# A change to a kernel

A Trainium2 kernel in Tile for eight cores. Each change is traced through the code before it is run; then its result is given, and at the end why.

## The inputs

From the reference program:

~~~python
D_MODEL = 1024
BATCH = 1
SEQ = 2048
DEPTH = 1
CHUNK = 64
Q_BLOCK = 2 * CHUNK
CONV_WIDTH = 31
D_CONV = D_MODEL // 2
SB_HEADS = 8
SB_HEAD_DIM = 64
D_SB = SB_HEADS * SB_HEAD_DIM
EPS = 1e-6
IN_SIZES = (2 * D_CONV, D_CONV, D_SB, D_SB, D_SB, D_SB, D_MODEL, D_MODEL)
D_IN = sum(IN_SIZES)
IN_SPLITS = tuple(int(i) for i in np.cumsum(IN_SIZES)[:-1])
kernel_name = "hybrid_conformer_conv_stickbreaking_gated"
_drawn_inputs = setup_float32
def setup_float32(seed: int = 0) -> dict:
    key = jax.random.key(0)
    ks = jax.random.split(key, 16)
    f32 = jnp.float32
    x = jax.random.normal(ks[0], (BATCH, SEQ, D_MODEL), f32)
    c = jax.random.normal(ks[1], (BATCH, D_MODEL), f32)
    w_ada = jax.random.normal(ks[2], (DEPTH, D_MODEL, 3 * D_MODEL), f32) * (0.1 * D_MODEL ** -0.5)
    b_small = 0.02 * jax.random.normal(ks[3], (DEPTH, 3 * D_MODEL), f32)
    b_ada = b_small + jnp.concatenate(
        [jnp.zeros((DEPTH, 2 * D_MODEL), f32), jnp.ones((DEPTH, D_MODEL), f32)], axis=-1)
    norm_g = 1.0 + 0.02 * jax.random.normal(ks[4], (DEPTH, D_MODEL), f32)
    w_in = jax.random.normal(ks[5], (DEPTH, D_MODEL, D_IN), f32) * D_MODEL ** -0.5
    q_gain = 1.0 + 0.02 * jax.random.normal(ks[6], (DEPTH, SB_HEAD_DIM), f32)
    k_gain = 1.0 + 0.02 * jax.random.normal(ks[7], (DEPTH, SB_HEAD_DIM), f32)
    w_dw = jax.random.normal(ks[8], (DEPTH, CONV_WIDTH, D_CONV), f32) * CONV_WIDTH ** -0.5
    b_dw = 0.02 * jax.random.normal(ks[9], (DEPTH, D_CONV), f32)
    ln_g = 1.0 + 0.02 * jax.random.normal(ks[10], (DEPTH, D_CONV), f32)
    ln_b = 0.02 * jax.random.normal(ks[11], (DEPTH, D_CONV), f32)
    w_conv_out = jax.random.normal(ks[12], (DEPTH, D_CONV, D_MODEL), f32) * D_CONV ** -0.5
    w_sb_out = jax.random.normal(ks[13], (DEPTH, D_SB, D_MODEL), f32) * D_SB ** -0.5
    w_out = jax.random.normal(ks[14], (DEPTH, D_MODEL, D_MODEL), f32) * D_MODEL ** -0.5
    return {"x": x, "c": c, "w_ada": w_ada, "b_ada": b_ada, "norm_g": norm_g, "w_in": w_in,
            "q_gain": q_gain, "k_gain": k_gain, "w_dw": w_dw, "b_dw": b_dw, "ln_g": ln_g,
            "ln_b": ln_b, "w_conv_out": w_conv_out, "w_sb_out": w_sb_out, "w_out": w_out}
def setup_float32(seed=0):
    import zlib
    import numpy as np
    out = dict(_drawn_inputs(seed))
    spreads = {}
    factors = {'norm_g': 6.537, 'q_gain': 8.0, 'k_gain': 8.0, 'b_dw': 7.866, 'ln_g': 8.0, 'ln_b': 8.0}
    for name, (base, spread) in spreads.items():
        noise = np.random.default_rng([zlib.crc32(name.encode()), seed]).standard_normal(out[name].shape)
        drawn = base * np.exp(spread * noise) if base else spread * noise
        out[name] = __import__('jax').numpy.asarray(drawn.astype(out[name].dtype))
    for name, factor in factors.items():
        out[name] = (out[name] * factor).astype(out[name].dtype)
    return out
def setup_inputs():
    return {k: jnp.asarray(v).astype(jnp.bfloat16) for k, v in setup_float32(0).items()}
~~~

## The kernel

This version passes the check below.

~~~python
import numpy as np
import ml_dtypes
from contextlib import ExitStack
import concourse.bass as bass
import concourse.tile as tile
from concourse import mybir
from concourse.replica_groups import get_cc_xor_peer_info
BF = mybir.dt.bfloat16
F32 = mybir.dt.float32
ACTF = mybir.ActivationFunctionType
ALU = mybir.AluOpType
AX = mybir.AxisListType
EPS = 1e-6
NC = 8
GROUPS = [list(range(NC))]
def input_shard_spec():
    cores = ("core_a", "core_b", "hbm")
    return {
        "w_ada": (None, None, cores),
        "b_ada": (None, cores),
    }
def _consts():
    eye = np.eye(128, dtype=np.float32)
    rev = eye[::-1].copy()
    a = np.arange(128)
    mask = np.where(a[None, :] > a[:, None], 0.0, -30000.0).astype(np.float32)
    ones = np.full((128, 128), 1.0 / 512, np.float32)
    return np.concatenate([eye, rev, mask, ones], axis=1).astype(ml_dtypes.bfloat16)
def kernel(tc, ins, outs):
    nc = tc.nc
    with ExitStack() as es:
        es.enter_context(tc.manual_schedule())
        _body(tc, nc, es, ins, outs[0])
def _body(tc, nc, es, ins, out):
    PE, ACT, DVE, POOL, SP = nc.tensor, nc.scalar, nc.vector, nc.gpsimd, nc.sync
    x32 = ins["x"][0].rearrange("(n h) d -> n h d", h=32)
    x128 = ins["x"][0].rearrange("(n h) d -> n h d", h=128)
    w_in = ins["w_in"][0].rearrange("(k p) n -> p k n", p=128)
    consts = nc.inline_tensor(_consts(), name="kconsts")
    eyef = nc.inline_tensor(np.eye(24, dtype=np.float32), name="keyef")
    flags = np.ones((NC, 128, 1), np.float32)
    flags[0] = 0.0
    flagt = nc.inline_tensor(flags, name="kflags")
    pw = es.enter_context(tc.sbuf_pool(name="pw", bufs=1))
    mm = es.enter_context(tc.psum_pool(name="mm", bufs=2))
    pa = es.enter_context(tc.sbuf_pool(name="pa", bufs=1))
    early = tc.sbuf_pool(name="early", bufs=1)
    pe_ = early.__enter__()
    p1 = tc.psum_pool(name="p1", bufs=1)
    pp = p1.__enter__()
    def load(dst, src, n=512):
        for c in range(0, src.shape[-1], n):
            SP.dma_start(out=dst[:, c : c + n], in_=src[:, c : c + n])
    cc = pe_.tile([128, 8], BF, name="cc")
    ACT.dma_start(out=cc[:], in_=ins["c"][0].rearrange("(p k) -> p k", k=8))
    wada = pe_.tile([128, 8, 384], BF, name="wada", tag="ws")
    wa = ins["w_ada"][0].rearrange("(p k) n -> p k n", k=8)
    for h in range(2):
        ACT.dma_start(out=wada[:, 4 * h : 4 * h + 4, :], in_=wa[:, 4 * h : 4 * h + 4, :])
    bada = pe_.tile([1, 384], BF, name="bada")
    POOL.dma_start(out=bada[:], in_=ins["b_ada"][:, :])
    kc = pw.tile([128, 512], BF, name="kc")
    POOL.dma_start(out=kc[:], in_=consts[:, :])
    eye = kc[:, 0:128]
    rev = kc[:, 128:256]
    maskb = kc[:, 256:384]
    on512 = kc[:, 384:512]
    ng = pe_.tile([8, 128], BF, name="ng")
    POOL.dma_start(out=ng[:], in_=ins["norm_g"][0].rearrange("(a b) -> a b", b=128))
    ef = pw.tile([24, 24], F32, name="ef")
    POOL.dma_start(out=ef[:], in_=eyef[:, :])
    wdwr = pe_.tile([31, 512], BF, name="wdwr")
    POOL.dma_start(out=wdwr[:], in_=ins["w_dw"][0])
    rows = pe_.tile([14, 128], BF, name="rows")
    POOL.dma_start(out=rows[12:13, 0:64], in_=ins["q_gain"][:, :])
    POOL.dma_start(out=rows[13:14, 0:64], in_=ins["k_gain"][:, :])
    pid = SP.partition_id()
    xt = pw.tile([128, 2, 1024], BF, name="xt")
    SP.dma_start(out=xt[:, 0, :], in_=x128[bass.ds(pid, 1), :, :].rearrange("a p d -> (a p) d"))
    SP.dma_start(out=xt[:, 1, :], in_=x128[bass.ds(pid + 8, 1), :, :].rearrange("a p d -> (a p) d"))
    wqkv = pw.tile([128, 8, 1536], BF, name="wqkv", tag="slotm")
    for k in range(2):
        load(wqkv[:, k, 0:1024], w_in[:, k, 1536:2560])
    epst = pw.tile([128, 1], F32, name="epst")
    DVE.memset(epst[:], EPS)
    mhalf = pw.tile([128, 1], F32, name="mhalf")
    DVE.memset(mhalf[:], -0.5)
    zero = pw.tile([128, 1], F32, name="zero")
    DVE.memset(zero[:], 0.0)
    idle = pw.tile([128, 128], BF, name="idle")
    DVE.memset(idle[:], 0.0)
    def keep_warm(n):
        ps = mm.tile([128, 512], F32, name="warm_ps", tag="mm")
        for i in range(n):
            PE.matmul(ps[:], lhsT=idle[:], rhs=idle[:].unsqueeze(1).broadcast_to([128, 4, 128]), start=i == 0, stop=i == n - 1)
    keep_warm(8)
    ss = pe_.tile([128, 3], F32, name="ss")
    DVE.memset(ss[:], 1024.0)
    csg = pe_.tile([128, 8], F32, name="csg")
    ACT.activation(csg[:], cc[:], ACTF.Sigmoid)
    warm = pe_.tile([128, 1], F32, name="warm")
    ACT.activation(warm[:], epst[:], ACTF.Sqrt)
    cact = pe_.tile([128, 8], BF, name="cact")
    DVE.tensor_mul(cact[:], csg[:], cc[:])
    mod_ps = mm.tile([1, 384], F32, name="mod_ps", tag="mm")
    for k in range(8):
        PE.matmul(mod_ps[:], lhsT=cact[:, k : k + 1], rhs=wada[:, k, :], start=k == 0, stop=k == 7)
    modr = pe_.tile([1, 384], F32, name="modr")
    DVE.tensor_add(modr[:], mod_ps[:], bada[:])
    keep_warm(11)
    mod24 = pw.tile([24, 128], F32, name="mod24")
    with tc.collective(replica_groups=GROUPS, shared_outs=[mod24[:]], sems=1) as col:
        (sem,) = col.sems
        inc = col.remote_dma_broadcast_einops(
            mod24[:],
            modr[:].rearrange("o (j e) -> o j e", e=128),
            remote_sem=sem,
            repeat="R o j e -> S (R j o) e",
        )
        col.wait_inc(sem, inc, acquire=[mod24[:]])
    DVE.tensor_copy(wqkv[0:1, 2:8, 0:1].rearrange("p k o -> p (k o)"), modr[0:1, 0:6])
    for k in range(2, 8):
        load(wqkv[:, k, 0:1024], w_in[:, k, 1536:2560])
    xh = pe_.tile([64, 1024], BF, name="xh")
    SP.dma_start(
        out=xh[0:32, :], in_=x32[bass.ds((pid * 4 + 63) % 64, 1), :, :].rearrange("a p d -> (a p) d")
    )
    SP.dma_start(out=xh[32:64, :], in_=x32[bass.ds(pid * 4 + 31, 1), :, :].rearrange("a p d -> (a p) d"))
    flag = pw.tile([128, 1], F32, name="flag")
    SP.dma_start(out=flag[:], in_=flagt[bass.ds(pid, 1), :, :].rearrange("a p d -> (a p) d"))
    for k in range(8):
        load(wqkv[:, k, 1024:1536], w_in[:, k, 2560:3072])
    wglu = pw.tile([128, 8, 1024], BF, name="wglu", tag="slotg")
    for k in range(8):
        load(wglu[:, k, :], w_in[:, k, 0:1024])
    wgab = pw.tile([128, 8, 1024], BF, name="wgab", tag="sloth")
    wga = wgab[:, :, 0:512]
    wgb = wgab[:, :, 512:1024]
    for k in range(8):
        load(wga[:, k, :], w_in[:, k, 1024:1536])
    for k in range(8):
        load(wgb[:, k, :], w_in[:, k, 3072:3584])
    rcv = pw.tile([128, 8, 4, 128], BF, name="rcv")
    sq = pe_.tile([128, 1024], BF, name="sq")
    rs0 = pe_.tile([128, 3], F32, name="rs0")
    rs = pe_.tile([128, 3], F32, name="rs")
    dhi = pe_.tile([128, 3, 128], BF, name="dhi")
    dlo = pe_.tile([128, 3, 128], BF, name="dlo")
    def scale_diag(a):
        ACT.activation(rs0[:, a : a + 1], ss[:, a : a + 1], ACTF.Sqrt, scale=1.0 / 1024, bias=epst[:])
        DVE.reciprocal(rs[:, a : a + 1], rs0[:, a : a + 1])
        DVE.tensor_scalar(dhi[:, a, :], eye, rs[:, a : a + 1], None, op0=ALU.mult)
        DVE.scalar_tensor_tensor(dlo[:, a, :], eye, rs[:, a : a + 1], dhi[:, a, :], op0=ALU.mult, op1=ALU.subtract)
    sq2 = pe_.tile([128, 1024], BF, name="sq2")
    ACT.activation(sq[:], xt[:, 0, :], ACTF.Square, accum_out=ss[:, 0:1])
    DVE.scalar_tensor_tensor(
        sq2[:], xt[:, 1, :], 1.0, xt[:, 1, :], op0=ALU.mult, op1=ALU.mult, accum_out=ss[:, 1:2]
    )
    scale_diag(0)
    scale_diag(1)
    POOL.dma_start(out=rows[12:13, 64:128], in_=ins["q_gain"][:, :])
    POOL.dma_start(out=rows[13:14, 64:128], in_=ins["k_gain"][:, :])
    POOL.dma_start(out=rows[0:4, :], in_=ins["b_dw"][0].rearrange("(a b) -> a b", b=128))
    POOL.dma_start(out=rows[4:8, :], in_=ins["ln_g"][0].rearrange("(a b) -> a b", b=128))
    POOL.dma_start(out=rows[8:12, :], in_=ins["ln_b"][0].rearrange("(a b) -> a b", b=128))
    POOL.memset(rcv[64:128], 0.0)
    gps = mm.tile([128, 8], BF, name="gps", tag="mm")
    PE.transpose(gps[:], ng[:], eye[0:8, 0:8])
    ngc = pw.tile([128, 8], F32, name="ngc")
    DVE.tensor_copy(ngc[:], gps[:])
    hT = pw.tile([128, 8, 320], BF, name="hT")
    xps = [pp.tile([128, 2, 256], F32, name="xp", tag="x", bufs=4) for _ in range(4)]
    for q in range(4):
        for i in range(2):
            j = 2 * q + i
            for a in range(2):
                o_ = xps[q][:, i, 128 * a : 128 * a + 128]
                lw = xt[:, a, 128 * j : 128 * j + 128]
                PE.matmul(o_, lhsT=lw, rhs=dhi[:, a, :], start=True, stop=False)
                PE.matmul(o_, lhsT=lw, rhs=dlo[:, a, :], start=False, stop=True)
    mps = mm.tile([128, 24], F32, name="mps", tag="mm")
    PE.transpose(mps[:], mod24[:], ef[:])
    keep_warm(4)
    gs = pw.tile([128, 8], F32, name="gs")
    shf = pw.tile([128, 8], F32, name="shf")
    DVE.scalar_tensor_tensor(gs[:], mps[:, 8:16], 1.0, ngc[:], op0=ALU.add, op1=ALU.mult)
    DVE.tensor_copy(shf[:], mps[:, 0:8])
    def modulate(eng, o_, i_, j):
        if eng is DVE:
            DVE.tensor_scalar(o_, i_, gs[:, j : j + 1], shf[:, j : j + 1], op0=ALU.mult, op1=ALU.add)
        else:
            ACT.activation(o_, i_, ACTF.Identity, bias=shf[:, j : j + 1], scale=gs[:, j : j + 1])
    for j in (0, 2, 1, 3, 4, 6, 5, 7):
        modulate(
            (DVE, ACT)[j // 2 % 2],
            hT[:, j, :].rearrange("p (a c) -> p a c", a=2)[:, :, 32:160],
            xps[j // 2][:, j % 2, :].rearrange("p (a c) -> p a c", a=2),
            j,
        )
    ACT.activation(sq[0:64, :], xh[:], ACTF.Square, accum_out=ss[0:64, 2:3])
    scale_diag(2)
    def hrev(j):
        return hT[:, j, :].rearrange("p (a c) -> p a c", a=2)[:, :, 159:31:-1]
    def hone(j, a):
        return hT[:, j, 160 * a + 32 : 160 * a + 160]
    def hfwd(j):
        return hT[:, j, :].rearrange("p (a c) -> p a c", a=2)[:, :, 32:160]
    mhl = pw.tile([128, 128], BF, name="mhl")
    DVE.memset(mhl[:], 0.0)
    DVE.tensor_copy(mhl[0:24, :], mod24[:])
    cols = pw.tile([128, 14], F32, name="cols")
    gain = pw.tile([128, 1], F32, name="gain")
    wdwT = pw.tile([128, 4, 31], F32, name="wdwT")
    wdwB = pw.tile([128, 4, 31], BF, name="wdwB")
    diags = {}
    def small_columns():
        rps = mm.tile([128, 14], BF, name="rps", tag="mm")
        PE.transpose(rps[:], rows[:], eye[0:14, 0:14])
        dps = mm.tile([128, 4, 32], BF, name="dps", tag="mm")
        for t in range(4):
            PE.transpose(dps[:, t, 0:31], wdwr[:, 128 * t : 128 * t + 128], eye[0:31, 0:31])
        DVE.tensor_copy(cols[:], rps[:])
        DVE.tensor_scalar(gain[:], cols[:, 12:13], cols[:, 13:14], 0.125, op0=ALU.mult, op1=ALU.mult)
        DVE.tensor_copy(wdwT[:], dps[:, :, 0:31])
        DVE.tensor_copy(wdwB[:], dps[:, :, 0:31])
    def build_diag(t, a=0, b=31):
        if a == 0:
            diags[t] = pa.tile([128, 31, 128], BF, name="diag", tag="diag", bufs=3)
        POOL.tensor_mul(
            diags[t][:, a:b, :],
            eye.unsqueeze(1).broadcast_to([128, b - a, 128]),
            wdwB[:, t, a:b].unsqueeze(2).broadcast_to([128, b - a, 128]),
        )
    snd = pe_.tile([64, 8, 4, 128], BF, name="snd", tag="ws")
    sndv = pe_.tile([64, 8, 2, 128], BF, name="sndv")
    rcvv = pw.tile([64, 8, 2, 128], BF, name="rcvv")
    def qk_mm(a, i):
        qk = pp.tile([128, 512], F32, name="qk", tag="x", bufs=4)
        for k in range(8):
            PE.matmul(qk[:], lhsT=hone(k, a), rhs=wqkv[:, k, 512 * i : 512 * i + 512], start=k == 0, stop=k == 7)
        sqk = pe_.tile([128, 512], F32, name="sqk", tag="sqk", bufs=2)
        ACT.activation(sqk[:], qk[:], ACTF.Square)
        s8 = pe_.tile([128, 8], F32, name="s8", tag="s8", bufs=2)
        DVE.tensor_reduce(s8[:], sqk[:].rearrange("p (h d) -> p h d", d=64), axis=AX.X, op=ALU.add)
        r8 = pe_.tile([128, 8], F32, name="r8", tag="r8", bufs=2)
        ACT.activation(r8[:], s8[:], ACTF.Sqrt, scale=1.0 / 64, bias=epst[:])
        i8 = pe_.tile([128, 8], F32, name="i8", tag="i8", bufs=2)
        DVE.reciprocal(i8[:], r8[:])
        qn = pe_.tile([128, 8, 64], BF, name="qn", tag="qn", bufs=3)
        DVE.tensor_mul(
            qn[:], qk[:].rearrange("p (h d) -> p h d", d=64), i8[:].unsqueeze(2).broadcast_to([128, 8, 64])
        )
        return qn
    def qk_tr(a, i, qn):
        tq = pp.tile([128, 4, 128], BF, name="tq", tag="t", bufs=2)
        for hp in range(4):
            PE.transpose(tq[:, hp, :], qn[:, 2 * hp : 2 * hp + 2, :].rearrange("p h d -> p (h d)"), rev)
        sv = snd[:, :, 2 * i + a, :].rearrange("p (m b) t -> p m b t", b=2)
        if i == 0:
            DVE.tensor_scalar(sv[:, :, 0, :], tq[0:64], gain[0:64, :], None, op0=ALU.mult)
            ACT.activation(sv[:, :, 1, :], tq[64:128], ACTF.Copy, scale=gain[64:128, :])
        else:
            DVE.tensor_copy(sv[:, :, 0, :], tq[0:64])
            ACT.copy(sv[:, :, 1, :], tq[64:128])
    vp = {}
    def v_half(hp, i):
        if i == 0:
            vp[hp] = mm.tile([128, 2, 256], F32, name="vps", tag="mm")
        vps = vp[hp]
        m = 2 * hp + i
        for k in range(8):
            PE.matmul(
                vps[:, i, :],
                lhsT=wqkv[:, k, 1024 + 128 * m : 1152 + 128 * m],
                rhs=hrev(k),
                start=k == 0,
                stop=k == 7,
            )
        if i == 1:
            sv = sndv[:, 4 * hp : 4 * hp + 4, :, :].rearrange("p (m a) c t -> p m a (c t)", a=2)
            DVE.tensor_copy(sv[:, :, 0, :], vps[0:64])
            ACT.copy(sv[:, :, 1, :], vps[64:128])
    def v_mm(hp):
        v_half(hp, 0)
        v_half(hp, 1)
    def halo_mm():
        hps = [pp.tile([128, 4, 64], F32, name="hps", tag="x", bufs=4) for _ in range(2)]
        for j in range(8):
            lw = xh[:, 128 * j : 128 * j + 128]
            o_ = hps[j // 4][:, j % 4, :]
            PE.matmul(o_, lhsT=lw, rhs=dhi[0:64, 2, 0:64], start=True, stop=False)
            PE.matmul(o_, lhsT=lw, rhs=dlo[0:64, 2, 0:64], start=False, stop=True)
        return hps
    def halo_mod(hps):
        for i in range(4):
            for h in range(2):
                j = 4 * h + i
                halo_o = hT[:, j, :].rearrange("p (a c) -> p a c", a=2)[:, :, 0:32]
                modulate((DVE, ACT)[h], halo_o, hps[h][:, i, :].rearrange("p (a c) -> p a c", a=2), j)
    q0 = qk_mm(0, 0)
    small_columns()
    q1 = qk_mm(0, 1)
    q2 = qk_mm(1, 0)
    hps = halo_mm()
    q3 = qk_mm(1, 1)
    for t in range(2):
        build_diag(t)
    qk_tr(0, 0, q0)
    halo_mod(hps)
    qk_tr(0, 1, q1)
    v_mm(0)
    qk_tr(1, 0, q2)
    v_half(1, 0)
    qk_tr(1, 1, q3)
    v_half(1, 1)
    f2 = "p r c t -> p r (c t)"
    with tc.collective(replica_groups=GROUPS, shared_outs=[rcv[0:64], rcvv[:]], sems=2) as col:
        for d_, s_, sem in ((rcv[0:64], snd[:], col.sems[0]), (rcvv[:], sndv[:], col.sems[1])):
            inc = col.remote_dma_broadcast_einops(
                d_.rearrange(f2), s_.rearrange(f2), remote_sem=sem, rearrange="R p S f -> S p R f"
            )
            col.wait_inc(sem, inc, acquire=[d_])
    wm = pw.tile([128, 2, 8, 1024], BF, name="wm", tag="slotm")
    for c in range(4):
        for k in range(8):
            load(
                wm[:, c // 2, k, 512 * (c % 2) : 512 * (c % 2) + 512],
                w_in[:, k, 3584 + 512 * c : 4096 + 512 * c],
            )
    wco = pw.tile([128, 4, 1024], BF, name="wco")
    for k in range(4):
        load(wco[:, k, :], ins["w_conv_out"][0, 128 * k : 128 * k + 128, :])
    wsb = pw.tile([128, 4, 1024], BF, name="wsb")
    for k in range(4):
        load(wsb[:, k, :], ins["w_sb_out"][0, 128 * k : 128 * k + 128, :])
    p1.__exit__(None, None, None)
    early.__exit__(None, None, None)
    pl = es.enter_context(tc.sbuf_pool(name="pl", bufs=1))
    mm2 = es.enter_context(tc.psum_pool(name="mm2", bufs=1))
    zp = es.enter_context(tc.psum_pool(name="zp", bufs=2))
    tpp = es.enter_context(tc.psum_pool(name="tpp", bufs=2))
    op_ = es.enter_context(tc.psum_pool(name="op", bufs=1))
    turn = [0]
    def bank(shape, name):
        turn[0] = (turn[0] + 1) % 3
        if turn[0] == 2:
            return mm2.tile(shape, F32, name=name, tag="mm2")
        return mm.tile(shape, F32, name=name, tag="mm")
    u = pw.tile([128, 4, 320], BF, name="u")
    ga = pw.tile([128, 4, 256], BF, name="ga")
    gb = pw.tile([64, 8, 256], BF, name="gb")
    sm = pw.tile([128, 16, 256], BF, name="sm")
    yam = sm[:, 0:8, :]
    vsb = pa.tile([128, 16, 64], BF, name="vsb")
    def glu(t):
        b_ps = bank([128, 320], "b_ps")
        for k in range(8):
            PE.matmul(b_ps[:], lhsT=wglu[:, k, 512 + 128 * t : 640 + 128 * t], rhs=hT[:, k, :], start=k == 0, stop=k == 7)
            yield 320
        sg = pw.tile([128, 320], F32, name="sg", tag="sg", bufs=1)
        ACT.activation(sg[:], b_ps[:], ACTF.Sigmoid)
        a_ps = bank([128, 320], "a_ps")
        for k in range(8):
            PE.matmul(a_ps[:], lhsT=wglu[:, k, 128 * t : 128 * t + 128], rhs=hT[:, k, :], start=k == 0, stop=k == 7)
            yield 320
        DVE.tensor_mul(u[:, t, :], a_ps[:], sg[:])
        DVE.tensor_scalar(u[:, t, 0:32], u[:, t, 0:32], flag[:], None, op0=ALU.mult)
    def proj256(ps, w, c0):
        for k in range(8):
            PE.matmul(ps, lhsT=w[:, k, c0 : c0 + 128], rhs=hfwd(k), start=k == 0, stop=k == 7)
            yield 256
    def gate(w, hp, mid=()):
        g_ps = bank([128, 2, 256], "g_ps")
        for i in range(2):
            yield from proj256(g_ps[:, i, :], w, 256 * hp + 128 * i)
            if i == 0:
                for f, t in mid:
                    f(t)
        sg = pw.tile([128, 2, 256], F32, name="sgg", tag="sgg", bufs=1)
        ACT.activation(sg[:], g_ps[:], ACTF.Sigmoid)
        return g_ps, sg
    def gate_a(hp, mid=()):
        g_ps, sg = yield from gate(wga, hp, mid)
        DVE.tensor_mul(ga[:, 2 * hp : 2 * hp + 2, :], g_ps[:], sg[:])
    def half4(ps, w, c0, a, mid=()):
        for i in range(4):
            for k in range(8):
                PE.matmul(
                    ps[:, i, :],
                    lhsT=w[:, k, c0 + 128 * i : c0 + 128 * i + 128],
                    rhs=hone(k, a),
                    start=k == 0,
                    stop=k == 7,
                )
                yield 128
            if i == 1:
                for f, t in mid:
                    f(t)
    def gate_b(a, mid=(), end=()):
        g_ps = bank([128, 4, 128], "g_ps")
        yield from half4(g_ps, wgb, 0, a, mid)
        for f, t in end:
            f(t)
        sg = pw.tile([128, 4, 128], F32, name="sgb", tag="sgg", bufs=1)
        ACT.activation(sg[:], g_ps[:], ACTF.Sigmoid)
        gv = gb[:, :, 128 * a : 128 * a + 128].rearrange("p (m b) t -> p m b t", b=2)
        for b in range(2):
            DVE.tensor_mul(gv[:, :, b, :], g_ps[64 * b : 64 * b + 64], sg[64 * b : 64 * b + 64])
    def mgate_b(q, a, mid=(), end=()):
        m_ps = bank([128, 4, 128], "m_ps")
        yield from half4(m_ps, wm[:, 1], 512 * q, a, mid)
        ACT.activation(sm[:, 8 + 4 * q : 12 + 4 * q, 128 * a : 128 * a + 128], m_ps[:], ACTF.Sigmoid)
        for f, t in end:
            f(t)
    def mgate(hp, mid=(), end=()):
        m_ps = bank([128, 2, 256], "m_ps")
        for i in range(2):
            yield from proj256(m_ps[:, i, :], wm[:, 0], 256 * hp + 128 * i)
            if i == 0:
                for f, t in mid:
                    f(t)
        ACT.activation(sm[:, 2 * hp : 2 * hp + 2, :], m_ps[:], ACTF.Sigmoid)
        for f, t in end:
            f(t)
    uc = pl.tile([128, 4, 256], F32, name="uc")
    ucb = pl.tile([128, 4, 256], BF, name="ucb")
    def conv(t, n=31):
        c_ps = bank([128, 2, 128], "c_ps")
        uv = u[:, t, :].rearrange("p (a c) -> p a c", a=2)
        for j in range(n):
            PE.matmul(c_ps[:], lhsT=diags[t][:, j, :], rhs=uv[:, :, j + 2 : j + 130], start=j == 0, stop=j == n - 1)
            yield 256
        cv = c_ps[:].rearrange("p a c -> p (a c)")
        ACT.activation(uc[:, t, :], cv, ACTF.Identity, bias=cols[:, t : t + 1])
        if n == 31:
            ACT.activation(ucb[:, t, :], cv, ACTF.Identity, bias=cols[:, t : t + 1])
    def conv_dve(t, j0):
        uv = u[:, t, :].rearrange("p (a c) -> p a c", a=2)
        ucv = uc[:, t, :].rearrange("p (a c) -> p a c", a=2)
        for j in range(j0, 31):
            src = uv[:, :, j + 2 : j + 130]
            if j == 0:
                DVE.tensor_scalar(ucv, src, wdwT[:, t, 0:1], cols[:, t : t + 1], op0=ALU.mult, op1=ALU.add)
            else:
                DVE.scalar_tensor_tensor(ucv, src, wdwT[:, t, j : j + 1], ucv, op0=ALU.mult, op1=ALU.add)
            yield
    def conv_round(t):
        ACT.activation(ucb[:, t, :], uc[:, t, :], ACTF.Copy)
    lnt = {}
    lnp = {}
    def ln_mean():
        mean = bank([128, 256], "mean")
        for t in range(4):
            PE.matmul(mean[:], lhsT=on512, rhs=ucb[:, t, :], start=t == 0, stop=t == 3)
            yield 256
        for t in range(4):
            DVE.tensor_sub(uc[:, t, :], uc[:, t, :], mean[:])
    def ln_sq(t):
        if t == 0:
            lnt["xsq"] = pl.tile([128, 4, 256], BF, name="xsq", tag="lnt", bufs=1)
        ACT.activation(lnt["xsq"][:, t, :], uc[:, t, :], ACTF.Square)
    rc = pl.tile([128, 2], F32, name="rc")
    rhl = pl.tile([128, 2, 2], BF, name="rhl")
    def ln_var():
        var = bank([128, 2], "var")
        for a in range(2):
            for t in range(4):
                PE.matmul(
                    var[:, a : a + 1],
                    lhsT=lnt["xsq"][:, t, 128 * a : 128 * a + 128],
                    rhs=on512[:, 0:1],
                    start=t == 0,
                    stop=t == 3,
                )
                yield 64
        DVE.tensor_scalar(rc[:], var[:], EPS, None, op0=ALU.add)
        POOL.tensor_tensor(rc[:], rc[:], mhalf[:].broadcast_to([128, 2]), op=ALU.pow)
        POOL.tensor_copy(rhl[:, 0, :], rc[:])
        POOL.tensor_sub(rhl[:, 1, :], rc[:], rhl[:, 0, :])
    def ln_rstd():
        r1 = bank([128, 256], "r1")
        lnp[0] = r1
        for a in range(2):
            for h in range(2):
                PE.matmul(
                    r1[:, 128 * a : 128 * a + 128],
                    lhsT=rhl[:, h, a : a + 1].broadcast_to([128, 128]),
                    rhs=eye,
                    start=h == 0,
                    stop=h == 1,
                )
                yield 128
    sls = {}
    def ln_a(t):
        DVE.tensor_mul(uc[:, t, :], uc[:, t, :], lnp[0][:])
    def ln_b(t):
        sl = pl.tile([128, 256], F32, name="sl", tag="sl", bufs=4)
        sls[t] = sl
        ACT.activation(sl[:], uc[:, t, :], ACTF.Sigmoid, scale=cols[:, 4 + t : 5 + t], bias=cols[:, 8 + t : 9 + t])
    def ln_c(t):
        if t == 0:
            lnt["u3"] = pl.tile([128, 4, 256], BF, name="u3", tag="lnt", bufs=1)
        u3 = lnt["u3"]
        sl = sls[t]
        DVE.tensor_scalar(
            uc[:, t, :], uc[:, t, :], cols[:, 4 + t : 5 + t], cols[:, 8 + t : 9 + t], op0=ALU.mult, op1=ALU.add
        )
        DVE.tensor_mul(sl[:], sl[:], ga[:, t, :])
        DVE.tensor_mul(u3[:, t, :], uc[:, t, :], sl[:])
    def ya(q, a):
        ts_ = slice(128 * a, 128 * a + 128)
        y_ps = bank([128, 4, 128], "y_ps")
        for i in range(4):
            c0 = 512 * q + 128 * i
            for k in range(4):
                PE.matmul(y_ps[:, i, :], lhsT=wco[:, k, c0 : c0 + 128], rhs=lnt["u3"][:, k, ts_], start=k == 0, stop=k == 3)
                yield 128
        DVE.tensor_mul(yam[:, 4 * q : 4 * q + 4, ts_], y_ps[:], sm[:, 4 * q : 4 * q + 4, ts_])
    wo_ = {}
    def load_wo():
        wo = pw.tile([128, 8, 1024], BF, name="wo", tag="slotg")
        wo_[0] = wo
        for k in range(8):
            load(wo[:, k, :], ins["w_out"][0, 128 * k : 128 * k + 128, :])
    gbc = pl.tile([128, 1024], F32, name="gbc")
    def gate_bc():
        for q in range(2):
            g_ps = bank([128, 512], "gb_ps")
            for i in range(4):
                j = 16 + 4 * q + i
                PE.matmul(
                    g_ps[:, 128 * i : 128 * i + 128],
                    lhsT=eye[:, j : j + 1].broadcast_to([128, 128]),
                    rhs=mhl[:],
                    start=True,
                    stop=True,
                )
                yield 128
            ACT.copy(gbc[:, 512 * q : 512 * q + 512], g_ps[:])
    scaled = []
    def gate_wout(k0, k1):
        scaled.extend(range(k0, k1))
        if len(scaled) == 8:
            done.add("wo")
        for k in range(k0, k1):
            POOL.tensor_mul(wo_[0][:, k, :], wo_[0][:, k, :], gbc[:])
    def kcol(t):
        return rcv[:, t % 8, 2 + t // 8, :]
    def vtrans():
        v_ps = tpp.tile([128, 16, 64], BF, name="v_ps", tag="tp")
        for t in range(16):
            PE.transpose(v_ps[:, t, :], rcvv[:, t % 8, t // 8, :], eye[0:64, 0:64])
        ACT.copy(vsb[:], v_ps[:])
    ostile = pl.tile([64, 2, 8, 128], BF, name="ostile")
    sw = {}
    def keys(t0, n):
        r = t0 % 8
        v = rcv[:, :, 2 + t0 // 8, :]
        return v[:, r : (r - n if r >= n else None) : -1, :]
    def score_chunk(T, c):
        nb = T + 1
        if c == 0:
            s = pa.tile([128, 2049], F32, name="s", tag="s", bufs=2)
            w = pl.tile([128, 2048], BF, name="w", tag="w", bufs=3)
            sw[T] = (s, w)
            POOL.memset(s[:, 0:1], 1.0)
        s, w = sw[T]
        qv = rcv[:, T % 8, T // 8, :]
        n = min(4, nb - c)
        z = zp.tile([128, 4, 128], F32, name="z", tag="z")
        b = 0
        if c == 0:
            PE.matmul(z[:, 0, :], lhsT=eye, rhs=maskb, start=True, stop=False)
            PE.matmul(z[:, 0, :], lhsT=qv, rhs=kcol(T), start=False, stop=True)
            b = 1
        while b < n:
            t0 = T - (c + b)
            m = min(n - b, t0 % 8 + 1)
            PE.matmul(z[:, b : b + m, :], lhsT=qv, rhs=keys(t0, m), start=True, stop=True)
            b += m
        ACT.activation(
            s[:, 1 + 128 * c : 1 + 128 * (c + n)],
            z[:, 0:n, :].rearrange("p b k -> p (b k)"),
            ACTF.Sigmoid,
            scale=-1.0,
        )
    def stick(T, a, b):
        s, w = sw[T]
        init = 1.0 if a == 0 else s[:, a : a + 1]
        DVE.tensor_tensor_scan(
            s[:, 1 + a : 1 + b],
            s[:, 1 + a : 1 + b],
            zero[:].broadcast_to([128, b - a]),
            init,
            op0=ALU.mult,
            op1=ALU.max,
        )
        POOL.tensor_sub(w[:, a:b], s[:, a:b], s[:, 1 + a : 1 + b])
    def first_half(T):
        nb = T + 1
        for c in range(0, nb, 4):
            score_chunk(T, c)
            if c == 4 and nb > 8:
                stick(T, 0, 1024)
            if c + 4 >= nb:
                stick(T, 1024 if nb > 8 else 0, 128 * nb)
            yield
    def second_half(T):
        nb = T + 1
        s, w = sw[T]
        o_ps = op_.tile([128, 64], F32, name="o_ps", tag="o")
        chunks = list(range(0, nb, 8))
        wts = []
        for c in chunks:
            n = min(8, nb - c)
            tp = tpp.tile([128, 1024], BF, name="wt_ps", tag="tp")
            for i in range(n):
                PE.transpose(tp[:, 128 * i : 128 * i + 128], w[:, 128 * (c + i) : 128 * (c + i) + 128], eye)
            wt = pa.tile([128, 1024], BF, name="wt", tag="wt", bufs=2)
            ACT.copy(wt[:, 0 : 128 * n], tp[:, 0 : 128 * n])
            wts.append(wt)
            yield
        for c, wt in zip(chunks, wts):
            for i in range(min(8, nb - c)):
                b = c + i
                PE.matmul(
                    o_ps[:],
                    lhsT=wt[:, 128 * i : 128 * i + 128],
                    rhs=vsb[:, T - b, :],
                    start=b == 0,
                    stop=b == nb - 1,
                )
            if c != chunks[-1]:
                yield
        ob = pa.tile([128, 64], BF, name="ob", tag="ob", bufs=2)
        ACT.copy(ob[:], o_ps[:])
        yield
        ot = op_.tile([64, 128], BF, name="ot", tag="o")
        PE.transpose(ot[:], ob[:], rev)
        ACT.copy(ostile[:, T // 8, T % 8, :], ot[:])
        yield
    small = {}
    S4 = ((3, 0), (2, 513), (0, 898), (1, 1027))
    def first_small():
        s = pa.tile([128, 2049], F32, name="s", tag="s", bufs=2)
        w = pl.tile([128, 2048], BF, name="w", tag="w", bufs=3)
        small["w"] = w
        for T, o in S4:
            POOL.memset(s[:, o : o + 1], 1.0)
        for group in (((3, 0),), ((2, 513), (0, 898)), ((1, 1027),)):
            z = zp.tile([128, 4, 128], F32, name="z", tag="z")
            c = 0
            for T, o in group:
                qv = rcv[:, T, 0, :]
                PE.matmul(z[:, c, :], lhsT=eye, rhs=maskb, start=True, stop=False)
                PE.matmul(z[:, c, :], lhsT=qv, rhs=kcol(T), start=False, stop=True)
                if T:
                    PE.matmul(z[:, c + 1 : c + 1 + T, :], lhsT=qv, rhs=keys(T - 1, T), start=True, stop=True)
                ACT.activation(
                    s[:, o + 1 : o + 129 + 128 * T],
                    z[:, c : c + T + 1, :].rearrange("p b k -> p (b k)"),
                    ACTF.Sigmoid,
                    scale=-1.0,
                )
                c += T + 1
            yield
        for T, o in S4:
            n = 128 * (T + 1)
            DVE.tensor_tensor_scan(
                s[:, o + 1 : o + 1 + n],
                s[:, o + 1 : o + 1 + n],
                zero[:].broadcast_to([128, n]),
                1.0,
                op0=ALU.mult,
                op1=ALU.max,
            )
        POOL.tensor_sub(w[:, 0:1283], s[:, 0:1283], s[:, 1:1284])
        yield
    def second_small():
        w = small["w"]
        blocks = [(T, o, b) for T, o in S4 for b in range(T + 1)]
        wts = []
        for c in (0, 5):
            tp = tpp.tile([128, 1024], BF, name="wt_ps", tag="tp")
            for i, (T, o, b) in enumerate(blocks[c : c + 5]):
                PE.transpose(tp[:, 128 * i : 128 * i + 128], w[:, o + 128 * b : o + 128 * b + 128], eye)
            wt = pa.tile([128, 1024], BF, name="wt", tag="wt", bufs=2)
            ACT.copy(wt[:, 0:640], tp[:, 0:640])
            wts.append(wt)
            yield
        o_ps = op_.tile([128, 4, 64], F32, name="o_ps", tag="o")
        for i, (T, o, b) in enumerate(blocks):
            PE.matmul(
                o_ps[:, T, :],
                lhsT=wts[i // 5][:, 128 * (i % 5) : 128 * (i % 5) + 128],
                rhs=vsb[:, T - b, :],
                start=b == 0,
                stop=b == T,
            )
        ob = pa.tile([128, 4, 64], BF, name="ob4")
        ACT.copy(ob[:], o_ps[:])
        yield
        ot = op_.tile([64, 4, 128], BF, name="ot", tag="o")
        for T in range(4):
            PE.transpose(ot[:, T, :], ob[:, T, :], rev)
        ACT.copy(ostile[:, 0, 0:4, :], ot[:])
        yield
    late = {}
    def open_late():
        t2 = pw.tile([128, 8192], BF, name="late2", tag="sloth")
        late["fall"] = [t2[:], wm[:, 0].rearrange("p k n -> p (k n)")]
        small_ = [pa.tile([128, 3968], BF, name="late", tag="diag", bufs=3) for _ in range(2)]
        late["fin"] = [small_[0][:, 1024 * i : 1024 * i + 1024] for i in range(2)]
        late["yT"] = [small_[1][:, 1024 * i : 1024 * i + 1024].rearrange("p (r d) -> p r d", r=8) for i in range(2)]
        late["orecv"] = [t[0:64, 2048:3072].rearrange("p (r d) -> p r d", r=8) for t in small_]
        late["og"] = [t[:, 3072:3584].rearrange("p (r d) -> p r d", r=4) for t in small_]
        cm = tc.collective(
            replica_groups=GROUPS,
            shared_outs=[late["fall"][0], late["fall"][1], late["orecv"][0], late["orecv"][1]],
            sems=8,
        )
        late["cm"] = cm
        late["col"] = cm.__enter__()
    def send_o(a):
        col = late["col"]
        sem = col.sems[6 + a]
        inc = col.remote_dma_broadcast_einops(
            late["orecv"][a], ostile[:, a], remote_sem=sem, rearrange="R p S f -> S p R f"
        )
        col.wait_inc(sem, inc, acquire=[late["orecv"][a]])
    def gate_o(a):
        ts_ = slice(128 * a, 128 * a + 128)
        og = late["og"][a]
        orv = late["orecv"][a].rearrange("p (m b) t -> p m b t", b=2)
        gv = gb[:].rearrange("p (m b) t -> p m b t", b=2)
        for b in range(2):
            DVE.tensor_mul(og[64 * b : 64 * b + 64], orv[:, :, b, :], gv[:, :, b, ts_])
    def final_y(a, q):
        ts_ = slice(128 * a, 128 * a + 128)
        og = late["og"][a]
        yT = late["yT"][a]
        y_ps = bank([128, 4, 128], "yb_ps")
        for i in range(4):
            c0 = 512 * q + 128 * i
            for k in range(4):
                PE.matmul(y_ps[:, i, :], lhsT=wsb[:, k, c0 : c0 + 128], rhs=og[:, k, :], start=k == 0, stop=k == 3)
                yield 128
        tmp = pl.tile([128, 4, 128], F32, name="ytmp", tag="ytmp", bufs=1)
        DVE.tensor_mul(tmp[:], y_ps[:], sm[:, 8 + 4 * q : 12 + 4 * q, ts_])
        DVE.tensor_add(yT[:, 4 * q : 4 * q + 4, :], tmp[:], yam[:, 4 * q : 4 * q + 4, ts_])
    def final_out(a, n, group):
        yT = late["yT"][a]
        fin = late["fin"][a]
        wo = wo_[0]
        assert len(scaled) == 8
        m = 1024 // n
        f_ps = [bank([128, m], "f_ps") for _ in group]
        for ks in ((0, 1, 2, 3), (4, 5, 6, 7)):
            for i, q in enumerate(group):
                qs = slice(m * q, m * q + m)
                for k in ks:
                    PE.matmul(f_ps[i][:], lhsT=yT[:, k, :], rhs=wo[:, k, qs], start=k == 0, stop=k == 7)
                    yield m
                if 7 in ks:
                    DVE.tensor_add(fin[:, qs], f_ps[i][:], xt[:, a, qs])
                    gather(a, q, n)
    def piece(a, q, n):
        m = 1024 // n
        return late["fall"][a][:, 8 * m * q : 8 * m * q + 8 * m].rearrange("p (r d) -> p r d", r=8)
    def gather(a, q, n):
        col = late["col"]
        sem = col.sems[q if a == 0 else 4 + q]
        m = 1024 // n
        dst = piece(a, q, n)
        for arm in tc.SwitchCoreId([mybir.EngineType.Pool], n=128):
            rank = arm.logical % NC
            if rank:
                peer = get_cc_xor_peer_info(arm.logical, rank, node_id_4=arm.node_id_4)
                col.remote_dma(
                    dst[:, rank, :],
                    late["fin"][a][:, m * q : m * q + m],
                    remote_sem=sem,
                    pid=peer.peer_pid,
                    routing_id=peer.peer_routing_id,
                    dma_engine_mask=peer.peer_dma_mask,
                )
            else:
                total = 0
                for r in range(1, NC):
                    peer = get_cc_xor_peer_info(arm.logical + r, r, node_id_4=arm.node_id_4)
                    total += bin(peer.peer_dma_mask).count("1")
                if (a, q) == (1, 0):
                    col.wait_entry_barrier(synchronizes=[late["fall"][0], late["fall"][1]])
                col.wait_inc(sem, total, acquire=[dst])
    def output(a, n):
        m = 1024 // n
        with tc.If(pid == 0):
            for q in range(n):
                o_ = out[0, 1024 * a : 1024 * a + 1024, m * q : m * q + m].rearrange("(r p) d -> p r d", p=128)
                SP.dma_start(out=o_[:, 0, :], in_=late["fin"][a][:, m * q : m * q + m])
                SP.dma_start(out=o_[:, 1:8, :], in_=piece(a, q, n)[:, 1:8, :])
    def call(f, *args):
        f(*args)
        yield 0
    def taps():
        yield from conv_dve(3, 0)
    def stream():
        yield from glu(3)
        yield from glu(2)
        yield from mgate(0)
        yield from mgate(1)
        yield from glu(0)
        yield from mgate(2)
        build_diag(2, 0, 8)
        yield from gate_bc()
        build_diag(2, 8, 16)
        yield from glu(1)
        build_diag(2, 16, 24)
        yield from call(load_wo)
        yield from mgate(3)
        build_diag(2, 24, 31)
        yield from conv(0)
        yield from conv(1)
        yield from conv(2)
        yield from gate_a(0)
        done.add("conv")
        yield from gate_a(1)
        done.add("ga")
        yield from gate_b(1)
        yield from mgate_b(0, 1)
        yield from gate_b(0)
        done.add("gb")
        yield from mgate_b(1, 1)
        yield from wait("u3", "late")
        yield from ya(0, 1)
        yield from ya(1, 1)
        yield from wait("og")
        yield from final_y(1, 0)
        yield from final_y(1, 1)
        yield from wait("wo")
        yield from final_out(1, 2, (0,))
        yield from final_out(1, 2, (1,))
        yield from spare
        yield from ya(0, 0)
        yield from ya(1, 0)
    def other_gates():
        for q in range(2):
            yield from mgate_b(q, 0)
    spare = other_gates()
    done = set()
    def wait(*names):
        while not done.issuperset(names):
            n = next(spare, None)
            yield 10**6 if n is None else n
    def need(name):
        while name not in done:
            fill(1)
    def run(g):
        for _ in g:
            pass
    def ln_round():
        need("conv")
        for _ in tap:
            pass
        conv_round(3)
    def each(f):
        for t in range(4):
            f(t)
    def ln_scale():
        run(ln_rstd())
        each(ln_a)
    def ln_out():
        need("ga")
        each(ln_c)
        done.add("u3")
    def late_start():
        need("gb")
        open_late()
        send_o(1)
        done.add("late")
    def late_gate():
        gate_o(1)
        done.add("og")
    hooks = {
        (0, 9): ln_round,
        (1, 11): lambda: run(ln_mean()),
        (0, 8): lambda: each(ln_sq),
        (1, 10): lambda: run(ln_var()),
        (0, 7): ln_scale,
        (1, 9): lambda: each(ln_b),
        (0, 6): ln_out,
        (2, 0): late_start,
        (0, 5): late_gate,
    }
    tap = taps()
    work = stream()
    def fill(n):
        while n > 0:
            c = next(work, None)
            if c is None:
                if n < 10**6:
                    keep_warm(2)
                return
            n -= c
    def more_taps(n):
        for _ in range(n):
            next(tap, None)
    fill(5500)
    steps = []
    for T in range(15, 5, -1):
        steps += [(0, T)] + ([(1, T + 2)] if T <= 13 else [])
    steps += [(2, 0), (1, 7), (0, 5), (1, 6), (0, 4), (3, 0), (1, 5), (1, 4)]
    x = 1000
    for kind, T in steps:
        if (kind, T) in hooks:
            hooks[kind, T]()
        if kind == 0:
            for i, _ in enumerate(first_half(T)):
                fill(x)
                if T < 13:
                    more_taps(3)
            if T == 15:
                vtrans()
        elif kind == 1:
            if 6 <= T <= 13 and T != 8:
                gate_wout(13 - T, 14 - T)
            for _ in second_half(T):
                fill(x)
            more_taps(1)
        else:
            if kind == 2:
                gate_wout(5, 6)
            for _ in (first_small if kind == 2 else second_small)():
                fill(x)
    send_o(0)
    fill(3000)
    gate_o(0)
    fill(10**9)
    last = [final_y(0, 0), final_y(0, 1), final_out(0, 4, (0, 1)), final_out(0, 4, (2, 3))]
    for g in last:
        for _ in g:
            pass
    late["cm"].__exit__(None, None, None)
    output(1, 2)
    output(0, 4)
~~~

## The check

Each version is built for the chip and then run in the instruction-level simulator with its race detector on. The run must end, and the outputs must be finite and agree with the reference within bounds. A version can fail by a data race, a semaphore race, a deadlock, NaN or inf, wrong values, a read of memory that it has not written, or a refusal by the build. The simulator fills memory that was never written with NaN and refuses most reads of bytes that still belong to an earlier tile. Tile gives a tile its slot at its first write; tiles of one tag take their slots in the order in which the code first writes them, while other ready work may be reordered; a deadlock over slots is found when the kernel is built.

## Change 1, to the kernel above

~~~diff
--- before.py
+++ after.py
@@ -817,13 +817,13 @@
         yield from glu(1)
         build_diag(2, 16, 24)
         yield from call(load_wo)
-        yield from mgate(3)
+        yield from conv(0)
         build_diag(2, 24, 31)
-        yield from conv(0)
         yield from conv(1)
         yield from conv(2)
+        done.add("conv")
+        yield from mgate(3)
         yield from gate_a(0)
-        done.add("conv")
         yield from gate_a(1)
         done.add("ga")
         yield from gate_b(1)
@@ -841,17 +841,18 @@
         yield from final_out(1, 2, (0,))
         yield from final_out(1, 2, (1,))
         yield from spare
-        yield from ya(0, 0)
-        yield from ya(1, 0)
     def other_gates():
         for q in range(2):
             yield from mgate_b(q, 0)
+        while "u3" not in done:
+            yield 10**6
+        for q in range(2):
+            yield from ya(q, 0)
     spare = other_gates()
     done = set()
     def wait(*names):
         while not done.issuperset(names):
-            n = next(spare, None)
-            yield 10**6 if n is None else n
+            yield next(spare, 10**6)
     def need(name):
         while name not in done:
             fill(1)
@@ -882,13 +883,13 @@
         gate_o(1)
         done.add("og")
     hooks = {
-        (0, 9): ln_round,
-        (1, 11): lambda: run(ln_mean()),
-        (0, 8): lambda: each(ln_sq),
-        (1, 10): lambda: run(ln_var()),
-        (0, 7): ln_scale,
-        (1, 9): lambda: each(ln_b),
-        (0, 6): ln_out,
+        (1, 11): ln_round,
+        (0, 8): lambda: run(ln_mean()),
+        (1, 10): lambda: each(ln_sq),
+        (0, 7): lambda: run(ln_var()),
+        (1, 9): ln_scale,
+        (0, 6): lambda: each(ln_b),
+        (1, 8): ln_out,
         (2, 0): late_start,
         (0, 5): late_gate,
     }
~~~

### Trace

1. Hunks in order.
 - Hunk 1 moves `mgate(3)` behind the three `conv` calls and `done.add("conv")` ahead of `gate_a(0)`. It touches `bank()` tiles (tags `mm` with 2 slots, `mm2` with 1), `diags`, `sm[:, 6:8]` and `wm[:, 0]`.
 - Hunk 2 moves `ya(0, 0)` and `ya(1, 0)` into `other_gates`, behind a spin on "u3". It also rewrites `wait`.
 - Hunk 3 moves seven layer-norm hooks to later steps: `uc`, `ucb`, `lnt`, `rhl`, `sl`, and the banks for `mean`, `var` and `r1`.

2. Convolution order. Does `conv(2)` still follow all of its taps? `build_diag(2, 24, 31)` is written after `conv(0)` and before `conv(1)`. `conv(0)` needs `diags[0]`, built by `for t in range(2): build_diag(t)`, and `u[:, 0]` from `glu(0)`. `conv(1)` follows `glu(1)`. All producers come first.

3. `mgate(3)` later. It reads `wm[:, 0]`, which becomes `late["fall"][1]` in `open_late`. That runs after `need("gb")`, and "gb" is added after `mgate(3)` in the stream. Its output `sm[:, 6:8]` is first read by `ya(1, ...)`, which is gated on "u3". `ln_out` sets "u3" only after `need("ga")`, which also lies behind `mgate(3)`. This is in order.

4. Layer-norm chain. The new sequence is `ln_round`, `ln_mean`, `ln_sq`, `ln_var`, `ln_scale`, `ln_b`, `ln_out`, the same as before. `xsq` and `u3` share the one-slot tag "lnt", and the last read of `xsq` is in `ln_var`, ahead of `u3`. `late_start` at (2, 0) still follows (1, 8), so `ostile[:, 1]` is complete when sent.

5. The generators interleave by column count, so does a suspended one ever hold a bank that a later one needs? This requires running `fill`. Stream yields, cumulative: glu3 16, glu2 32, mgate0 48, mgate1 64, glu0 80, mgate2 96, gate_bc 104, glu1 120, load_wo 121, conv0 152, conv1 183, conv2 214, mgate3 230, gate_a0 246, gate_a1 262, gate_b(1) 294, mgate_b(0,1) 326, gate_b(0) 358, mgate_b(1,1) 390. Then `wait("u3", "late")`, `ya(0, 1)` to 406, `ya(1, 1)` to 422, and `wait("og")`. A `fill(1000)` takes 4 yields of 320 or 256 columns, or 8 yields of 128.

6. First trips. `fill(5500)` takes 18 yields (17 × 320 = 5440). Fills per step: `first_half` makes 4 for T = 15..12, 3 for T = 11..8, 2 below; `second_half` makes 5 for T ≥ 8 and 3 below. Positions: (0,15) 34, (0,14) 50, (0,13) 66, (1,15) 86, (0,12) 106, (1,14) 127, (0,11) 139, (1,13) 159, (0,10) 171, (1,12) 191, (0,9) 203. `load_wo` (121) precedes the first `gate_wout`, so that read is covered.

7. Middle trips. At (1,11) `need("conv")` pulls to 215, then five fills reach 235. (0,8) issues `mean` while `gate_a(0)` is open, ending at 247. (1,10) ends at 272. (0,7) issues `var` with `gate_b(1)` open and ends at 288. (1,9) issues `r1`, still with `gate_b(1)` open, and ends at 328. (0,6) ends at 344. (1,8) adds "u3" and ends at 384. At most two extra banks are taken while one is open, and three slots exist, so these places close.

8. Last trips. At (2, 0) `late_start` finds "gb" set and adds "late". Its four fills go 392, 400, 408, 416. On reaching 390 the stream finds `wait("u3", "late")` already satisfied and draws nothing from `spare`. At (1, 7), three fills take 24 yields: 6 finish `ya(1, 1)`, and 18 come from `spare` through `wait("og")`. `mgate_b(0, 0)` has 32 yields, so it stops at 18 with its `m_ps` open: 14 matmuls and the closing `ACT.activation(sm[:, 8 + 4 * q ...` are unwritten.

9. At (0, 5) `late_gate` runs first and does `done.add("og")`. On resuming, `while not done.issuperset(names)` ends, so `spare` is left in mid-tile. Two fills write all 16 yields of `final_y(1, 0)`. At (1, 6), `gate_wout(7, 8)` brings `scaled` to 8 and adds "wo". Its first two fills write `final_y(1, 1)`. The third meets `wait("wo")`, already satisfied, and enters `final_out(1, 2, (0,))`, which calls `bank`. `spare` resumes only at `yield from spare`, after both `final_out` calls.

10. Which slot does each hold? `bank` gives `mm2` to every call whose number is 2 modulo 3. Counting: glu3 and glu2 1–4, mgate0 5, mgate1 6, glu0 7–8, mgate2 9, gate_bc 10–11, glu1 12–13, conv0..2 14–16, mgate3 17, gate_a0 18, mean 19, gate_a1 20, gate_b(1) 21, var 22, r1 23, mgate_b(0,1) 24, gate_b(0) 25, mgate_b(1,1) 26, ya 27 and 28. The open `m_ps` is call 29, and 29 mod 3 = 2: it holds `mm2`. `final_y` takes 30 and 31, both `mm`. `f_ps` is call 32, again `mm2`.

11. `mm2 = es.enter_context(tc.psum_pool(name="mm2", bufs=1))` has a single slot. `f_ps` cannot be first written until `m_ps` is released, which needs its last 14 matmuls and its sigmoid. Those matmuls are written behind the `f_ps` matmuls on the same engine, and `tc.manual_schedule()` is in force. The Trainium skill's page on PSUM states that MATMULs start and complete in program order, and its TensorE page allows only LDWEIGHTS to be pulled ahead. The first `f_ps` matmul therefore waits on matmuls behind itself: a cycle.

12. Could the earlier order have met the same thing? There "conv" came after `gate_a(0)`, so `need("conv")` at (0, 9) jumped from 191 to 247. The stream reached `wait("u3", "late")` during (1, 9), and "late" was still unset through (1, 8). `spare` was therefore drained of all 64 yields (26, 42, 64) before any `final_*` call. The later hooks and the early "conv" remove that drain.

13. The remaining places. `yield next(spare, 10**6)` matches the old fallback. The spin on "u3" yields 10**6, which ends a `fill`. It would not be reached with "u3" unset here. `ya(q, 0)` would read `u3` after `ln_c` and `sm[:, 0:8]` after all four `mgate` calls. No unwritten read appears.

14. Weighing. The slot cycle follows from fixed Python counts and has wide margin, since any stop between 1 and 31 yields of `mgate_b(0, 0)` leaves `mm2` held. It is met when the kernel is built, ahead of any value check. The one doubt is whether the builder could move the remaining `m_ps` matmuls ahead, which manual scheduling speaks against. The forecast is a deadlock over the `mm2` slot.

Verdict before the run: it deadlocks (chance of passing: 6 in 100).

### Result

The version deadlocked.

~~~text
concourse.bass_interp.DeadlockException: Deadlock detected!
Tile f_ps_1889 (needed by I-1890, InstMatmult from kernel.py::762) is waiting for a slot of tag 'mm2' of pool 'mm2' (bufs=1); all of that tag's slots are held by m_ps_1778.
If the tiles on a line above must be live at the same time, raise bufs= for their tag or give some of them another tag.
Core 0, ins I-1891, InstMatmult from kernel.py::762 deadlocked waiting for instruction I-1890, InstMatmult from kernel.py::762 to start in instruction I-1891
Core 0, ins I-1896, InstMatmult from kernel.py::573 deadlocked waiting for instruction I-1891, InstMatmult from kernel.py::762 to start in instruction I-1896
Core 0, ins I-1897, InstMatmult from kernel.py::574 deadlocked waiting for instruction I-1896, InstMatmult from kernel.py::573 to start in instruction I-1897
Core 0, ins I-1898, InstMatmult from kernel.py::579 deadlocked waiting for instruction I-1897, InstMatmult from kernel.py::574 to start in instruction I-1898
Core 0, ins I-1899, InstActivation from kernel.py::581 deadlocked waiting for instruction I-1898, InstMatmult from kernel.py::579 to complete in instruction I-1899
Core 0, ins I-1899, InstActivation from kernel.py::581 deadlocked waiting for instruction I-1897, InstMatmult from kernel.py::574 to complete in instruction I-1899
Core 0, ins I-1900, InstMatmult from kernel.py::762 deadlocked waiting for instruction I-1891, InstMatmult from kernel.py::762 to start in instruction I-1900
Core 0, ins I-1900, InstMatmult from kernel.py::762 deadlocked waiting for instruction I-1898, InstMatmult from kernel.py::579 to start in instruction I-1900
Core 0, ins I-1903, InstMatmult from kernel.py::579 deadlocked waiting for instruction I-1896, InstMatmult from /opt
~~~

## Trying a fix

Steps 8 to 11 already found this: `m_ps_1778`, left open by `mgate_b(0, 0)`, holds the one slot of `mm2` that `f_ps_1889` needs for I-1890. A repair can let `wait` return only once the tile drawn from `spare` is closed, at every `wait`.

~~~diff
--- before.py
+++ after.py
@@ -842,15 +842,20 @@
         yield from final_out(1, 2, (1,))
         yield from spare
+    def whole(g):
+        done.discard("whole")
+        yield from g
+        done.add("whole")
+        yield 0
     def other_gates():
         for q in range(2):
-            yield from mgate_b(q, 0)
+            yield from whole(mgate_b(q, 0))
         while "u3" not in done:
             yield 10**6
         for q in range(2):
-            yield from ya(q, 0)
+            yield from whole(ya(q, 0))
     spare = other_gates()
-    done = set()
+    done = {"whole"}
     def wait(*names):
-        while not done.issuperset(names):
+        while not done.issuperset(("whole", *names)):
             yield next(spare, 10**6)
     def need(name):
~~~

`wait("og")` now writes the last 14 matmuls of `mgate_b(0, 0)` and its sigmoid, then returns at `yield 0`. `m_ps` (call 29) is closed ahead of `f_ps` (call 32), so `mm2` is free. Later calls each open after the previous spare tile closes. The spin on "u3" keeps "whole" set, so it cannot hang. The remaining risk is a fault in the moved layer-norm steps or the sends that the deadlock hid; the printed order shows none. Chance of passing: 89 in 100.

The patched version passed the check.

The run confirms that, with `m_ps` closed before `wait` returns, the kernel builds and passes; the patched version was not run on a chip. The patch cures the fault and keeps every hunk of the change. It orders somewhat more than the fault required: the rest of `mgate_b(0, 0)` now precedes `final_y(1, 0)`, although only `f_ps` needed its slot. The guard on `ya(q, 0)` was not tested alone.

## Why change 1 failed

The rule is in the code: `mm2` has `bufs=1`, and the matmuls are held in written order, so an open tile on `mm2` must get its last matmuls before any matmul of the next tile there is written. `wait` tested `done` between single yields and did not ask whether the drawn tile was closed. In the passing kernel `wait("u3", "late")` drew 26, 42, then all 64 yields before "late" was set.

On a chip. The build stops while the instructions are being ordered, so no program exists and nothing reaches a chip.

The trace in hindsight. The forecast was right. Steps 8 to 11 decided it, and the message bears them out. Recounting the yields of step 5, the positions of steps 6 and 7, the bank numbers of step 10 and the old drain in step 12 gives the same values. The doubt in step 14, whether the builder could move the remaining `m_ps` matmuls ahead, is settled by the result: it did not. The patched version passed, so the deadlock hid no second fault that the check can see.

To carry over. When a change shifts a hand-interleaved schedule, and a waiting loop draws single yields from a generator that holds a PSUM tile, count whether the wait can end in mid-tile and which slot the next tiles on that queue need. Protection that came from the old timing has to be recounted.
